# A change to a kernel

A Trainium2 kernel in Tile. Each change is traced through the code before it is run; then its result is given, and at the end why.

## The inputs

From the reference program:

~~~python
D_MODEL = 1024
BATCH = 1
SEQ = 512
DEPTH = 2
MLA_HEADS = 4
MLA_Q_LORA = 384
MLA_KV_LORA = 256
MLA_NOPE_DIM = 128
MLA_ROPE_DIM = 64
MLA_V_DIM = 128
MLA_WIDTH = MLA_HEADS * MLA_V_DIM
ROPE_THETA = 10000.0
Q_BLOCK = 128
MLSTM_HEADS = 4
MLSTM_HEAD_DIM = 64
MLSTM_WIDTH = MLSTM_HEADS * MLSTM_HEAD_DIM
MLSTM_CONV = 5
MLSTM_CHUNK = 64
FNET_GROUPS = 4
FNET_GROUP_DIM = 64
FNET_WIDTH = FNET_GROUPS * FNET_GROUP_DIM
MIX_WIDTH = MLA_WIDTH + MLSTM_WIDTH + FNET_WIDTH
IN_SPLITS = (MLA_Q_LORA, MLA_KV_LORA, MLA_ROPE_DIM, MLSTM_WIDTH, MLSTM_WIDTH, MLSTM_WIDTH, 4 * MLSTM_HEADS, FNET_WIDTH)
D_IN = MLA_Q_LORA + MLA_KV_LORA + MLA_ROPE_DIM + 3 * MLSTM_WIDTH + 4 * MLSTM_HEADS + FNET_WIDTH
D_FF = 2816
PLE_DIM = 256
EPS = 1e-6
kernel_name = 'hybrid_mla_mlstm_fnet_macaron_encoder'
~~~

The reference program's inputs, by name, type and shape:

~~~text
x: float32 [1, 512, 1024]
p: float32 [2, 1, 512, 256]
positions: int32 [1, 512]
ffn1_norm: float32 [2, 1024]
ffn1_w_gate: float32 [2, 1024, 2816]
ffn1_w_up: float32 [2, 1024, 2816]
ffn1_w_down: float32 [2, 2816, 1024]
mix_norm: float32 [2, 1024]
w_in: float32 [2, 1024, 1744]
mla_q_norm: float32 [2, 384]
mla_w_uq: float32 [2, 384, 768]
mla_kv_norm: float32 [2, 256]
mla_w_ukv: float32 [2, 256, 1024]
mlstm_conv_w: float32 [2, 5, 256]
mlstm_conv_b: float32 [2, 256]
mlstm_w_q: float32 [2, 4, 64, 64]
mlstm_w_k: float32 [2, 4, 64, 64]
mlstm_i_bias: float32 [2, 2, 4]
mlstm_f_bias: float32 [2, 2, 4]
mlstm_head_norm: float32 [2, 256]
mlstm_skip: float32 [2, 256]
fnet_w: float32 [2, 4, 64, 64]
fnet_b: float32 [2, 256]
w_out: float32 [2, 1024, 1024]
ffn2_norm: float32 [2, 1024]
ffn2_w_gate: float32 [2, 1024, 2816]
ffn2_w_up: float32 [2, 1024, 2816]
ffn2_w_down: float32 [2, 2816, 1024]
ple_gate_norm: float32 [2, 1024]
ple_w_gate: float32 [2, 1024, 1024]
ple_w_proj: float32 [2, 256, 1024]
ple_post_norm: float32 [2, 1024]
final_norm: float32 [1024]
~~~

## The kernel

This version passes the check below. Parts that the changes do not touch are left out, as marked.

~~~python
import math
from contextlib import ExitStack
import numpy as np
import concourse.bass as bass
import concourse.tile as tile
from concourse import mybir
from concourse._compat import with_exitstack
F32 = mybir.dt.float32
F32R = mybir.dt.float32r
I32 = mybir.dt.int32
AF = mybir.ActivationFunctionType
ALU = mybir.AluOpType
AX = mybir.AxisListType
P = 128
L = 2
D = 1024
T = 512
NT = T // P
NK = D // P
DFF = 2816
NF = DFF // P
QL = 384
KVL = 256
NH = 4
PLE = 256
EPS = 1e-6
HALF = T // 2
NB = HALF + 2
CHUNK = 8 * P
MLA_SCALE = (128 + 64) ** -0.5
_G = {}
# ... lines 32 to 36 left out
GW = _off
NG = L * GW + 8
C_ID = 0
C_ID2 = C_ID + P
C_DFT = C_ID2 + 64
C_INV = C_DFT + 2 * P
C_SGN = C_INV + 1
C_N = C_SGN + 1
TWO_PI = 2.0 * math.pi
# ... lines 46 to 48 left out
CH = {}
_n = 0
def _chunks(name, count):
    global _n
    CH[name] = _n
    _n += count
# ... lines 55 to 68 left out
NCH = _n
@with_exitstack
def trunk(ctx: ExitStack, tc, xT, pT, pos, W, gains, cst, dftc, out):
    nc = tc.nc
    pools = lambda name, bufs, **kw: ctx.enter_context(tc.tile_pool(name=name, bufs=bufs, **kw))
# ... lines 74 to 76 left out
    wp = pools("wp", 3)
    sp = pools("sp", 2)
    ps = pools("ps", 4, space=bass.MemoryType.PSUM)
    def bank(tag="ps"):
        return ps.tile([P, T], F32, tag=tag, name=tag)
    mm = nc.tensor.matmul
    V, S, G = nc.vector, nc.scalar, nc.gpsimd
    gv = cp.tile([P, NG], F32, name="gv")
    nc.scalar.dma_start(gv, gains)
    cs = cp.tile([P, C_N], F32, name="cs")
    ident = cs[:, C_ID:C_ID + P]
    ones = cp.tile([P, 1], F32, name="ones")
    V.memset(ones, 1.0)
    identr = cp.tile([P, P], F32R, name="identr")
    ident2 = cp.tile([P, 64], F32R, name="ident2")
    mask = cp.tile([P, 2 * P], F32R, name="mask")
    def late_constants():
        S.copy(identr, ident)
        S.copy(ident2, cs[:, C_ID2:C_ID2 + 64])
        m = sp.tile([P, T], F32, tag="sq", name="m", bufs=1)[:, 0:2 * P]
        V.memset(m, 0.0)
        for d in range(2):
            b = m[:, d * P:(d + 1) * P]
            sgn = 1 if d == 0 else -1
            G.affine_select(b, b, pattern=[[sgn, P]], compare_op=ALU.is_ge, fill=-1e30, base=0, channel_multiplier=-sgn)
        S.copy(mask, m)
    def gcol(l, name, i=0):
        o, _ = _G[name]
        c = l * GW + o + i
        return gv[:, c:c + 1]
    def lo_of(lo, x, hi):
        V.tensor_tensor(lo, x, hi.bitcast(F32), op=ALU.subtract)
    def split(hi, lo, x):
        S.copy(hi, x)
        lo_of(lo, x, hi)
    ahead = {}
    def stream(l, c, width=CHUNK):
        if (l, c) in ahead:
            return ahead.pop((l, c))
        raw = wp.tile([P, width], F32, tag="wraw", name="wraw", bufs=3)
        nc.sync.dma_start(raw, W[l, c, :, 0:width])
        hi = wp.tile([P, width], F32R, tag="whi", name="whi")
        lo = wp.tile([P, width], F32R, tag="wlo", name="wlo")
        split(hi, lo, raw)
        return hi, lo
    def mm3(o, wh, wl, xh, xl, first, last):
        mm(o, wh, xh, start=first, stop=False)
        mm(o, wh, xl, start=False, stop=False)
        mm(o, wl, xh, start=False, stop=last)
    def rsqrt(y, v, n):
        s = sp.tile([P, n], I32, tag="rs_i", name="rs_i")
        V.tensor_single_scalar(s, v.bitcast(I32), 1, op=ALU.arith_shift_right)
        g = sp.tile([P, n], I32, tag="rs_g", name="rs_g")
        V.tensor_scalar(g, s, -1.0, 1597463007.0, op0=ALU.mult, op1=ALU.add)
        g = g.bitcast(F32)
        for i in range(3):
            a = sp.tile([P, n], F32, tag="rs_a", name="rs_a")
            V.scalar_tensor_tensor(a, g, -0.5, g, op0=ALU.mult, op1=ALU.mult)
            V.tensor_tensor(a, a, v, op=ALU.mult)
            t = y if i == 2 else sp.tile([P, n], F32, tag="rs_y", name="rs_y")
            V.scalar_tensor_tensor(t, a, 1.5, g, op0=ALU.add, op1=ALU.mult)
            g = t
    class Norm:
        def __init__(self, n):
            self.n, self.acc = n, None
        def add(self, x):
            if self.acc is None:
                self.acc = sp.tile([P, T], F32, tag="sqacc", name="sqacc")
                S.activation(self.acc, x, AF.Square)
            else:
                sq = sp.tile([P, T], F32, tag="sq", name="sq", bufs=1)
                S.activation(sq, x, AF.Square)
                V.tensor_tensor(self.acc, self.acc, sq, op=ALU.add)
        def tok(self):
            pt = bank("pm")
            for c in range(NT):
                mm(pt[:, c:c + 1], self.acc[:, c * P:(c + 1) * P], ones, start=True, stop=True)
            var = sp.tile([P, NT], F32, tag="var", name="var")
            V.tensor_scalar(var, pt[:, 0:NT], 1.0 / self.n, EPS, op0=ALU.mult, op1=ALU.add)
            r = sp.tile([P, NT], F32, tag="rtok", name="rtok", bufs=4)
            rsqrt(r, var, NT)
            return r
        def bc(self, r, scale=1.0):
            pb = bank("pm")
            for c in range(NT):
                mm(pb[:, c * P:(c + 1) * P], r[:, c:c + 1].to_broadcast([P, P]), ident, start=True, stop=True)
            rb = sp.tile([P, T], F32, tag="rbc", name="rbc", bufs=3)
            S.activation(rb, pb, AF.Copy, scale=scale)
            return rb
    cosT = cp.tile([P, T], F32, name="cosT")
    sinT = cp.tile([P, T], F32, name="sinT")
    def rope_tables():
        def tile(tag, dt=F32, bufs=None):
            return sp.tile([P, T], dt, tag=tag, name="rope", bufs=bufs)
# ... lines 171 to 178 left out
        V.tensor_scalar(k, k, big, None, op0=ALU.add)
# ... lines 180 to 182 left out
        V.tensor_scalar(k1, k, big1, None, op0=ALU.add)
        V.tensor_scalar(k1, k1, -big1, None, op0=ALU.add)
        k0 = tile("sqacc")
        V.tensor_tensor(k0, k, k1, op=ALU.subtract)
        for m, cc in ((k1, _c1), (k0, _c1), (k1, _c2), (k0, _c2), (k, _c3)):
            V.scalar_tensor_tensor(r, m, -cc, r, op0=ALU.mult, op1=ALU.add)
        V.tensor_scalar(r, r, math.pi, -math.pi, op0=ALU.min, op1=ALU.max)
        sn = tile("sq", bufs=1)
        S.activation(sn, r, AF.Sin)
        S.activation(r, r, AF.Sin, scale=0.5)
        V.tensor_scalar(sinT, sn, cs[:, C_SGN:C_SGN + 1], None, op0=ALU.mult)
        V.tensor_tensor(r, r, r, op=ALU.mult)
        V.tensor_scalar(cosT, r, -2.0, 1.0, op0=ALU.mult, op1=ALU.add)
    h = hp.tile([P, NK, T], F32, name="h")
    class Stage:
        def __init__(self, g):
            self.g, self.norm = g, Norm(D)
            self.hi, self.lo = [None] * NK, [None] * NK
        def chunk(self, m, norm=True):
            xh = xp.tile([P, T], F32R, tag="xh", name="xh", bufs=NK)
            S.activation(xh, h[:, m], AF.Copy, scale=self.g(m))
            xl = xp.tile([P, T], F32R, tag="xl", name="xl", bufs=NK)
            V.scalar_tensor_tensor(xl, h[:, m], self.g(m), xh.bitcast(F32), op0=ALU.mult, op1=ALU.subtract)
            self.hi[m], self.lo[m] = xh, xl
            if norm:
                self.norm.add(h[:, m])
        def finish(self):
            self.rt = self.norm.tok()
            self.rb = self.norm.bc(self.rt)
    def blocks(o, hi, lo, st, base=0):
        for k in range(NK):
            b = slice((base + k) * P, (base + k + 1) * P)
            mm3(o, hi[:, b], lo[:, b], st.hi[k], st.lo[k], k == 0, k == NK - 1)
    def ffn(l, cgu, cd, st, nxt, first=False):
        with tc.tile_pool(name="ap", bufs=2) as ap:
            acts, todo = [], []
            def gated(pg, pu):
                t = ap.tile([P, T], F32, tag="t", name="t")
                V.tensor_tensor(t, pg, st.rb, op=ALU.mult)
                S.activation(t, t, AF.Silu)
                a = ap.tile([P, T], F32, tag="a", name="a")
                V.tensor_tensor(a, pu, t, op=ALU.mult)
                ah = ap.tile([P, T], F32R, tag="ah", name="ah", bufs=NF)
                al = ap.tile([P, T], F32R, tag="al", name="al", bufs=NF)
                split(ah, al, a)
                acts.append((ah, al))
            for f in range(NF):
                ps2 = []
                for i in range(2):
                    wh, wl = stream(l, cgu + 2 * f + i)
                    ps2.append(bank("pm" if i else "ps"))
                    blocks(ps2[i], wh, wl, st)
                todo.append(ps2)
                if f == 1:
                    st.finish()
                if f >= 1:
                    for x in todo:
                        gated(*x)
                    todo = []
                if first and f == 3:
                    late_constants()
                    rope_tables()
            cur, at = None, -1
            for m in range(NK):
                py = bank("pm" if m % 2 else "ps")
                for f in range(NF):
                    b = m * NF + f
                    if b // 8 != at:
                        at = b // 8
                        cur = stream(l, cd + at)
                    c = slice((b % 8) * P, (b % 8 + 1) * P)
                    mm3(py, cur[0][:, c], cur[1][:, c], acts[f][0], acts[f][1], f == 0, f == NF - 1)
                y = ap.tile([P, T], F32, tag="t", name="t")
                V.tensor_tensor(y, py, st.rb, op=ALU.mult)
                V.scalar_tensor_tensor(h[:, m], y, 0.5, h[:, m], op0=ALU.mult, op1=ALU.add)
                nxt.chunk(m)
    def mix(l, st, nxt):
        with tc.tile_pool(name="mp", bufs=1) as mp:
            SLOTS = {"t2": 5, "tm": 3, "w1": 6, "sx": 4, "cx": 4, "m": 6, "hs": 2, "lat": 10}
            def t2(name, tag="t2", dt=F32):
                return mp.tile([P, T], dt, tag=tag, name=name, bufs=SLOTS[tag])
            def pair(name, tag):
                return t2(name + "h", tag, F32R), t2(name + "l", tag, F32R)
            def xpair():
                return (xp.tile([P, T], F32R, tag="xh", name="xh", bufs=NK),
                        xp.tile([P, T], F32R, tag="xl", name="xl", bufs=NK))
            def inT(i, tag="ps"):
                wh, wl = stream(l, CH["inT"] + i)
                pt = bank(tag)
                blocks(pt, wh, wl, st)
                return pt
            ys = [None] * NK
            def tokens(first, n, width):
                per = -(-NK // n)
                pns = [bank() for _ in range(NT)]
                for k in range(NK):
                    if k % per == 0:
                        wh, wl = stream(l, first + k // per, width * min(per, NK - k))
                    b = slice((k % per) * width, (k % per + 1) * width)
                    for c in range(NT):
                        ts = slice(c * P, (c + 1) * P)
                        xh, xl, pn = st.hi[k][:, ts], st.lo[k][:, ts], pns[c][:, 0:width]
                        mm(pn, xh, wh[:, b], start=k == 0, stop=False)
                        mm(pn, xh, wl[:, b], start=False, stop=False)
                        mm(pn, xl, wh[:, b], start=False, stop=k == NK - 1)
                return pns
            va = mp.tile([P, NT, NH, 65], F32, name="va")
            V.memset(va[:, :, :, 64:65], 1.0)
            g16 = mp.tile([P, NT, 16], F32, name="g16")
            o = l * GW + _G["ifb"][0]
            pns = tokens(CH["inN"], 3, 272)
            pmx = [inT(j, "pm") for j in range(2)]
            st.finish()
            for c in range(NT):
                V.scalar_tensor_tensor(g16[:, c], pns[c][:, 256:272], st.rt[:, c:c + 1], gv[:, o:o + 16],
                                       op0=ALU.mult, op1=ALU.add)
                S.activation(va[:, c, :, 0:64], pns[c][:, 0:256].rearrange("p (h d) -> p h d", d=64), AF.Copy,
                             scale=st.rt[:, c:c + 1])
            f8 = g16[:, :, 8:16]
            na = mp.tile([P, NT, 8], F32, name="na")
            V.scalar_tensor_tensor(na, f8, -1.0, f8, op0=ALU.mult, op1=ALU.min)
            S.activation(na, na, AF.Exp)
            S.activation(na, na, AF.Ln, bias=1.0)
            gp = mp.tile([P, NT, 2, 2, 32], F32, name="gp")
            V.memset(gp, 0.0)
            V.tensor_copy(gp[:, :, 0, :, 0:4], g16[:, :, 0:8].rearrange("p c (d h) -> p c d h", d=2))
            for d in range(2):
                V.scalar_tensor_tensor(gp[:, :, 1, d, 0:4], f8[:, :, 4 * d:4 * d + 4], 0.0, na[:, :, 4 * d:4 * d + 4],
                                       op0=ALU.min, op1=ALU.subtract)
            def row(name):
                return t2(name, "w1")[0:64]
            zrow = row("zrow")[:, 0:P]
            V.memset(zrow, 0.0)
            pq = bank("pm")
            for c in range(NT):
                nc.tensor.transpose(pq[:, c * P:(c + 1) * P], gp[:, c].rearrange("p q d h -> p (q d h)"), ident)
            iT, lfT = row("iT"), row("lfT")
            S.copy(iT, pq[0:64])
            V.tensor_copy(lfT, pq[64:128])
            mT, bT = row("mT"), row("bT")
            for d in range(2):
                q = slice(32 * d, 32 * d + 32)
                v = slice(None) if d == 0 else slice(None, None, -1)
                V.tensor_tensor_scan(mT[q, v], lfT[q, v], iT[q, v], 0.0, op0=ALU.add, op1=ALU.max)
                for c in range(NT):
                    bc, lc = bT[q, c * P:(c + 1) * P], lfT[q, c * P:(c + 1) * P]
                    V.tensor_tensor_scan(bc[:, v], zrow[q], lc[:, v], 0.0, op0=ALU.add, op1=ALU.add)
            mprev = mp.tile([64, NT], F32, name="mprev")
            V.memset(mprev, 0.0)
# ... lines 332 to 335 left out
            blm = mp.tile([64, NT], F32, name="blm")
            V.tensor_tensor(blm[0:32], b3[0:32, :, P - 1], m3[0:32, :, P - 1], op=ALU.subtract)
            V.tensor_tensor(blm[32:64], b3[32:64, :, 0], m3[32:64, :, 0], op=ALU.subtract)
            dec = mp.tile([64, NT], F32, name="dec")
            V.tensor_tensor(dec, blm, mprev, op=ALU.add)
            S.activation(dec, dec, AF.Exp)
            qhl = mp.tile([P, T], F32R, name="qhl")
            rhl = mp.tile([P, T], F32R, name="rhl")
            qa, qb = t2("qa"), t2("qb")
            V.tensor_tensor(iT, iT, bT, op=ALU.subtract)
            V.tensor_tensor(bT, bT, mT, op=ALU.subtract)
# ... lines 347 to 350 left out
            for q, z, w in ((qa, iT, blm), (qb[64:128], bT, mprev)):
                V.tensor_tensor(q[0:64].rearrange("p (c t) -> p c t", t=P), z.rearrange("p (c t) -> p c t", t=P),
                                w.unsqueeze(2).to_broadcast([64, NT, P]), op=ALU.add)
            cols = []
            for n, z in ((1, qa), (2, qb)):
                pq = bank("pm")
                w = 64 * n
                for c in range(NT):
                    nc.tensor.transpose(pq[:, c * w:(c + 1) * w], z[0:w, c * P:(c + 1) * P], ident[0:w, 0:w])
                src = pq[:, 0:NT * w].rearrange("p (c a d h) -> p c a d h", a=n, d=2, h=32)[:, :, :, :, 0:4]
                for a in range(n):
                    dst = mp.tile([P, NT, 2, 4], F32, name="col%d%d" % (n, a))
                    S.activation(dst, src[:, :, a], AF.Exp)
                    cols.append(dst)
            wsN, emN, wstN = cols
            pd = bank("pm")
            for j in range(4):
                for e in range(2):
                    r = 32 * (j // 2) + 2 * (j % 2) + e
                    mm(pd[64 * e:64 * e + 64, 4 * j:4 * j + 4], ident[0:64, r:r + 1].to_broadcast([64, 64]), dec,
                       start=True, stop=True)
            decN = mp.tile([P, 4, NT], F32, name="decN")
            V.tensor_copy(decN, pd[:, 0:16].rearrange("p (j c) -> p j c", c=NT))
            xc, xcs, sg = [], [], []
            for j in range(2):
                mx = t2("mx")
                V.tensor_tensor(mx, pmx[j], st.rb, op=ALU.mult)
                acc = t2("cacc")
                V.tensor_scalar(acc, mx, gcol(l, "cw", 2 * 2 + j), None, op0=ALU.mult)
                for i in (0, 1, 3, 4):
                    a, b = max(0, 2 - i), T - max(0, i - 2)
                    V.scalar_tensor_tensor(acc[:, a:b], mx[:, a + i - 2:b + i - 2], gcol(l, "cw", 2 * i + j), acc[:, a:b],
                                           op0=ALU.mult, op1=ALU.add)
                x1 = t2("xc", "sx")
                S.activation(x1, acc, AF.Silu, bias=gcol(l, "cb", j))
                hl = pair("xc", "cx")
                split(hl[0], hl[1], x1)
                V.tensor_scalar(x1, x1, gcol(l, "skip", j), None, op0=ALU.mult)
                xc.append(x1)
                xcs.append(hl)
            swh, swl = stream(l, CH["small"], 768)
            qT, kT, kN = [], [], []
            for j in range(2):
                for i, dst in ((0, qT), (1, kT)):
                    b = slice((2 * i + j) * P, (2 * i + j + 1) * P)
                    pt = bank("pm")
                    mm3(pt, swh[:, b], swl[:, b], xcs[j][0], xcs[j][1], True, True)
                    r = t2("qk", "m")
                    if i == 0:
                        S.activation(r, pt, AF.Copy, scale=0.125)
                    else:
                        S.copy(r, pt)
                    dst.append(r)
                b = slice((2 + j) * P, (3 + j) * P)
                pt = bank("pm")
                for c in range(NT):
                    ts = slice(c * P, (c + 1) * P)
                    mm3(pt[:, ts], xcs[j][0][:, ts], xcs[j][1][:, ts], swh[:, b], swl[:, b], True, True)
                r = t2("kN", "m")
                S.copy(r, pt)
                kN.append(r)
            Cst = [mp.tile([P, NT, 2, 65], F32, name="cst%d" % j) for j in range(2)]
            for d in range(2):
                order = (0, 1, 2) if d == 0 else (3, 2, 1)
                for j in range(2):
                    kw = t2("kw", "tm").rearrange("p (c h e) -> p c h e", c=NT, h=2)
                    V.tensor_tensor(kw, kN[j].rearrange("p (c h e) -> p c h e", c=NT, h=2),
                                    wsN[:, :, d, 2 * j:2 * j + 2].unsqueeze(3).to_broadcast([P, NT, 2, 64]), op=ALU.mult)
                    pu = bank("pm")
                    for i, c in enumerate(order):
                        for e in range(2):
                            mm(pu[64 * e:64 * e + 64, 65 * i:65 * i + 65], kw[:, c, e], va[:, c, 2 * j + e],
                               start=True, stop=True)
                    step = 1 if d == 0 else -1
                    for i, c in enumerate(order):
                        u = pu[:, 65 * i:65 * i + 65]
                        if i == 0:
                            V.tensor_copy(Cst[j][:, c + step, d], u)
                        else:
                            V.scalar_tensor_tensor(Cst[j][:, c + step, d], Cst[j][:, c, d],
                                                   decN[:, 2 * d + j, c:c + 1], u, op0=ALU.mult, op1=ALU.add)
            hs = [t2("hs", "hs") for _ in range(2)]
            for hd in range(NH):
                j, e = hd // 2, hd % 2
                er = slice(64 * e, 64 * e + 64)
                pS = bank("pm")
                for c in range(NT):
                    ts = slice(c * P, (c + 1) * P)
                    mm(pS[:, ts], kT[j][er, ts], qT[j][er, ts], start=True, stop=True)
                hN = mp.tile([P, 2, NT, 65], F32, tag="hN", name="hN", bufs=2)
                for d in range(2):
                    pr = bank("pm")
                    one = ident2[:, 32 * d + hd:32 * d + hd + 1].to_broadcast([P, P])
                    mm(pr, one, rhl, start=True, stop=False)
                    for c in range(NT):
                        ts = slice(c * P, (c + 1) * P)
                        mm(pr[:, ts], qhl[:, ts], one, start=False, stop=False)
                        mm(pr[:, ts], identr, mask[:, d * P:(d + 1) * P], start=False, stop=c == NT - 1)
                    E = t2("E", "tm")
                    S.activation(E, pr, AF.Exp)
                    V.tensor_tensor(E, E, pS, op=ALU.mult)
                    po = bank("pm")
                    for c in range(NT):
                        mm(po[:, 65 * c:65 * c + 65], E[:, c * P:(c + 1) * P], va[:, c, hd], start=True, stop=True)
                    cc = (1, 2, 3) if d == 0 else (0, 1, 2)
                    for c in cc:
                        mm(po[:, 260 + 65 * (c - cc[0]):260 + 65 * (c - cc[0]) + 65], qT[j][er, c * P:(c + 1) * P],
                           Cst[j][er, c, d], start=True, stop=True)
                    ti = t2("ti", "tm")[:, 0:195].rearrange("p (c v) -> p c v", v=65)
                    V.tensor_tensor(ti, po[:, 260:455].rearrange("p (c v) -> p c v", v=65),
                                    wstN[:, cc[0]:cc[0] + 3, d, hd].unsqueeze(2).to_broadcast([P, 3, 65]), op=ALU.mult)
                    pi3 = po[:, 0:260].rearrange("p (c v) -> p c v", v=65)
                    V.tensor_tensor(hN[:, d, cc[0]:cc[0] + 3], pi3[:, cc[0]:cc[0] + 3], ti, op=ALU.add)
                    lone = 0 if d == 0 else 3
                    S.copy(hN[:, d, lone], pi3[:, lone])
                den = sp.tile([P, 2, NT], F32, tag="den", name="den")
                V.scalar_tensor_tensor(den, hN[:, :, :, 64], -1.0, hN[:, :, :, 64], op0=ALU.mult, op1=ALU.max)
                V.tensor_tensor(den, den, emN[:, :, :, hd].rearrange("p c d -> p d c"), op=ALU.max)
                V.reciprocal(den, den)
                V.tensor_tensor(hN[:, :, :, 0:64], hN[:, :, :, 0:64], den.unsqueeze(3).to_broadcast([P, 2, NT, 64]),
                                op=ALU.mult)
                V.tensor_tensor(hs[j].rearrange("p (c e d) -> p c e d", c=NT, e=2)[:, :, e], hN[:, 0, :, 0:64],
                                hN[:, 1, :, 0:64], op=ALU.add)
            zs = [pair("z%d" % i, "lat") for i in range(2)]
            pns = tokens(CH["inF"], 2, 256)
            for c in range(NT):
                pn = pns[c]
                zh, zl = (z[:, (c % 2) * 256:(c % 2 + 1) * 256] for z in zs[c // 2])
                S.activation(zh, pn[:, 0:256], AF.Copy, scale=st.rt[:, c:c + 1])
                V.scalar_tensor_tensor(zl, pn[:, 0:256], st.rt[:, c:c + 1], zh.bitcast(F32),
                                       op0=ALU.mult, op1=ALU.subtract)
            dh, dl = [], []
            for i in range(2):
                raw = wp.tile([P, NT * NB], F32, tag="wraw", name="wraw", bufs=3)
                nc.sync.dma_start(raw, dftc[i])
                a = wp.tile([P, NT * NB], F32R, tag="whi", name="whi")
                b = wp.tile([P, NT * NB], F32R, tag="wlo", name="wlo")
                split(a, b, raw)
                dh.append(a)
                dl.append(b)
            fw = mp.tile([P, 2 * P], F32, name="fw")
            nc.sync.dma_start(fw, W[l, CH["small"], :, 512:768])
            pm = bank()
            for j in range(2):
                for i in range(2):
                    b = slice((2 * j + i) * P, (2 * j + i + 1) * P)
                    mm(pm[:, b], cs[:, C_DFT + i * P:C_DFT + (i + 1) * P], fw[:, j * P:(j + 1) * P], start=True, stop=True)
            mh, ml = pair("m", "lat")
            split(mh, ml, pm)
            for j in range(2):
                E2 = []
                for i in range(2):
                    mb = slice((2 * j + i) * P, (2 * j + i + 1) * P)
                    pu = bank()
                    for c in range(NT):
                        b = slice(c * NB, (c + 1) * NB)
                        zb = slice((c % 2) * 256 + j * P, (c % 2) * 256 + (j + 1) * P)
                        zh, zl = zs[c // 2]
                        mm3(pu[:, 0:NB], zh[:, zb], zl[:, zb], dh[i][:, b], dl[i][:, b], c == 0, c == NT - 1)
                    uh, ul = pair("u", "lat")
                    split(uh[:, 0:NB], ul[:, 0:NB], pu[:, 0:NB])
                    pe = bank()
                    mm3(pe[:, 0:NB], mh[:, mb], ml[:, mb], uh[:, 0:NB], ul[:, 0:NB], True, True)
                    E2.append(pe)
                os = t2("os")
                S.copy(os[:, 0:NB], E2[1][:, 0:NB])
                y = t2("yf")
                fb = gcol(l, "fb", j)
                V.scalar_tensor_tensor(y[:, 0:HALF + 1], E2[0][:, 0:HALF + 1], fb, os[:, 0:HALF + 1],
                                       op0=ALU.add, op1=ALU.subtract)
                V.scalar_tensor_tensor(y[:, T - 1:HALF:-1], E2[0][:, 1:HALF], fb, os[:, 1:HALF],
                                       op0=ALU.add, op1=ALU.add)
                ys[6 + j] = pair("y", "cx")
                split(*ys[6 + j], y)
            def latent(first, n, gname, width, scale=1.0):
                nm = Norm(width)
                fs, out = [], []
                for j in range(n):
                    pt = inT(first + j)
                    f = t2("lat")
                    V.tensor_tensor(f, pt, st.rb, op=ALU.mult)
                    nm.add(f)
                    fs.append(f)
                rb = nm.bc(nm.tok(), scale)
                for j, f in enumerate(fs):
                    V.scalar_tensor_tensor(f, f, gcol(l, gname, j), rb, op0=ALU.mult, op1=ALU.mult)
                    out.append(pair("lat", "lat"))
                    split(*out[j], f)
                return out
            def rope(src):
                rot = t2("rot")
                for q in range(4):
                    nc.scalar.dma_start(rot[32 * q:32 * q + 32], src[32 * (q ^ 1):32 * (q ^ 1) + 32])
                V.tensor_tensor(src, src, cosT, op=ALU.mult)
                V.tensor_tensor(rot, rot, sinT, op=ALU.mult)
                V.tensor_tensor(src, src, rot, op=ALU.add)
                hl = pair("rope", "w1")
                split(*hl, src)
                return hl
            ck = latent(4, 2, "kvn", KVL)
            pt = inT(6)
            kr = t2("kr")
            V.tensor_tensor(kr, pt, st.rb, op=ALU.mult)
            krh, krl = rope(kr)
            cq = latent(7, 3, "qn", QL, MLA_SCALE)
            for j in range(2):
                pt = inT(2 + j)
                s = t2("sg", "sx")
                V.tensor_tensor(s, pt, st.rb, op=ALU.mult)
                S.activation(s, s, AF.Sigmoid)
                sg.append(s)
            for j in range(2):
                h4 = hs[j].rearrange("p (g d) -> p g d", d=64)
                hv = t2("hv", "tm")
                S.activation(hv, hs[j], AF.Square)
                ssq = sp.tile([P, 2 * NT], F32, tag="ssq", name="ssq")
                V.tensor_reduce(ssq, hv.rearrange("p (g d) -> p g d", d=64), axis=AX.X, op=ALU.add)
                V.tensor_scalar(ssq, ssq, 1.0 / 64, EPS, op0=ALU.mult, op1=ALU.add)
                rr = sp.tile([P, 2 * NT], F32, tag="rr", name="rr")
                rsqrt(rr, ssq, 2 * NT)
                V.tensor_tensor(h4, h4, rr.unsqueeze(2).to_broadcast([P, 2 * NT, 64]), op=ALU.mult)
                pt = bank("pm")
                for c in range(NT):
                    nc.tensor.transpose(pt[:, c * P:(c + 1) * P], hs[j][:, c * P:(c + 1) * P], ident)
                y = t2("ym", "tm")
                V.scalar_tensor_tensor(y, pt, gcol(l, "hn", j), xc[j], op0=ALU.mult, op1=ALU.add)
                V.tensor_tensor(y, y, sg[j], op=ALU.mult)
                ys[4 + j] = pair("y", "sx")
                split(*ys[4 + j], y)
            def up(wh, wl, base, src):
                pt = bank()
                for j in range(len(src)):
                    b = slice((base + j) * P, (base + j + 1) * P)
                    mm3(pt, wh[:, b], wl[:, b], src[j][0], src[j][1], j == 0, j == len(src) - 1)
                return pt
            def ups(hd):
                wh, wl = stream(l, CH["ukq"] + hd, 640)
                k, q = xpair(), xpair()
                split(*k, up(wh, wl, 0, ck))
                split(*q, up(wh, wl, 2, cq))
                return k, q
            def rotary():
                wh, wl = stream(l, CH["uqr"], 768)
                for i in range(2):
                    f = t2("f")
                    S.copy(f, up(wh, wl, 3 * i, cq))
                    yield rope(f)
            def values():
                wh, wl = stream(l, CH["ukvv"])
                for c in range(NT):
                    pt = bank()
                    ts = slice(c * P, (c + 1) * P)
                    for j in range(2):
                        b = slice(j * T, (j + 1) * T)
                        mm3(pt, ck[j][0][:, ts], ck[j][1][:, ts], wh[:, b], wl[:, b], j == 0, j == 1)
                    v = xpair()
                    split(*v, pt)
                    yield v
            def scores(hd, k, q):
# ... lines 610 to 612 left out
                for c in range(NT):
# ... lines 614 to 620 left out
                    mx = sp.tile([P, 1], F32, tag="mxs", name="mxs", bufs=4)
                    V.tensor_reduce(mx, pS, axis=AX.X, op=ALU.max, negate=True)
                    pr = t2("prob", "m")
                    sm = sp.tile([P, 1], F32, tag="sms", name="sms", bufs=4)
                    S.activation(pr, pS, AF.Exp, bias=mx, accum_out=sm)
                    V.reciprocal(sm, sm)
                    dg = mp.tile([P, P], F32, tag="dg", name="dg", bufs=NT)
# ... lines 628 to 652 left out
            for m in range(NK):
                wh, wl = stream(l, CH["out"] + m)
                po = bank("pm" if m % 2 else "ps")
                ks = (6, 7, 4, 5, 0, 1, 2, 3)
                for i, k in enumerate(ks):
                    b = slice(k * P, (k + 1) * P)
                    mm3(po, wh[:, b], wl[:, b], ys[k][0], ys[k][1], i == 0, i == NK - 1)
                V.tensor_tensor(h[:, m], h[:, m], po, op=ALU.add)
                nxt.chunk(m)
    def ple(l, st, nxt):
        with tc.tile_pool(name="pp", bufs=2) as pp:
            raw = wp.tile([P, 2 * T], F32, tag="wraw", name="wraw", bufs=3)
            nc.sync.dma_start(raw, pT[l])
            ph = wp.tile([P, 2 * T], F32R, tag="whi", name="whi")
            pl = wp.tile([P, 2 * T], F32R, tag="wlo", name="wlo")
            split(ph, pl, raw)
            nm = Norm(D)
            es = []
            wj = None
            for m in range(NK):
                if m % 4 == 0:
                    wj = stream(l, CH["proj"] + m // 4)
                pe = bank("pm" if m % 2 else "ps")
                for j in range(2):
                    b = slice((2 * (m % 4) + j) * P, (2 * (m % 4) + j + 1) * P)
                    mm3(pe, wj[0][:, b], wj[1][:, b], ph[:, j * T:(j + 1) * T], pl[:, j * T:(j + 1) * T], j == 0, j == 1)
                e = pp.tile([P, T], F32, tag="e", name="e", bufs=NK)
                S.copy(e, pe)
                nm.add(e)
                es.append(e)
            st.finish()
            rb = nm.bc(nm.tok())
            for m in range(NK):
                V.scalar_tensor_tensor(es[m], es[m], gcol(l, "post", m), rb, op0=ALU.mult, op1=ALU.mult)
            for m in range(NK):
                gh, gl = stream(l, CH["gate"] + m)
                pg = bank("pm" if m % 2 else "ps")
                blocks(pg, gh, gl, st)
                t = pp.tile([P, T], F32, tag="t", name="t")
                V.tensor_tensor(t, pg, st.rb, op=ALU.mult)
                s = pp.tile([P, T], F32, tag="s", name="s")
                S.activation(s, t, AF.Sigmoid)
                V.tensor_tensor(s, s, es[m], op=ALU.mult)
                V.tensor_tensor(h[:, m], h[:, m], s, op=ALU.add)
                nxt(m)
    def stage(l, name):
        return Stage(lambda m: gcol(l, name, m))
    st = stage(0, "ffn1")
    for m in range(NK):
        nc.scalar.dma_start(h[:, m], xT[:, m])
        st.chunk(m, norm=False)
        if m in (0, 2, 4):
            c = CH["f1gu"] + m // 2
            ahead[0, c] = stream(0, c)
    nc.scalar.dma_start(cs, cst)
    for m in range(NK):
        st.norm.add(h[:, m])
    for l in range(L):
        s_mix, s_f2, s_pl = stage(l, "mix"), stage(l, "ffn2"), stage(l, "pleg")
        ffn(l, CH["f1gu"], CH["f1d"], st, s_mix, l == 0)
        mix(l, s_mix, s_f2)
        ffn(l, CH["f2gu"], CH["f2d"], s_f2, s_pl)
        if l + 1 < L:
            st = stage(l + 1, "ffn1")
            ple(l, s_pl, st.chunk)
        else:
            nm = Norm(D)
            ple(l, s_pl, lambda m: nm.add(h[:, m]))
            rb = nm.bc(nm.tok())
            for m in range(NK):
                V.scalar_tensor_tensor(h[:, m], h[:, m], gv[:, L * GW + m:L * GW + m + 1], rb, op0=ALU.mult, op1=ALU.mult)
                (nc.sync if m % 2 else nc.scalar).dma_start(out[:, m], h[:, m])
def _lhs(w):
    k, m = w.shape
    return w.reshape(k // P, P, m // P, P).transpose(2, 1, 0, 3).reshape(m // P, P, k)
def _rhs(w):
    k, n = w.shape
    return w.reshape(k // P, P, n).transpose(1, 0, 2).reshape(P, -1)
def _cols(v):
    return v.reshape(-1, P).T
def _pack(a):
    W = np.zeros((L, NCH, P, CHUNK), np.float32)
    gains = np.zeros((P, NG), np.float32)
    for l in range(L):
        def put(name, i, blk):
            W[l, CH[name] + i, :, :blk.shape[1]] = blk
# ... lines 739 to 748 left out
        cq, ckv, kr, mx, mv, mo, mif, fin = (w[:, o[i]:o[i + 1]] for i in range(8))
# ... lines 750 to 753 left out
        tiles = _lhs(np.concatenate([mx, mo, ckv, kr, kr, cq], 1))
        for i in range(10):
            put("inT", i, tiles[i])
# ... lines 757 to 794 left out
def _constants():
    cst = np.zeros((P, C_N), np.float64)
    cst[:, C_ID:C_ID + P] = np.eye(P)
    cst[:, C_ID2:C_ID2 + 64] = np.tile(np.eye(64), (2, 1))
# ... lines 799 to 811 left out
def kernel(**inputs):
# ... lines 813 to 826 left out
    args = [nc.dram_tensor(f"in_{n}", v.shape, mybir.dt.from_np(v.dtype), kind="ExternalInput").ap()
            for n, v in arrays.items()]
    args.append(nc.dram_tensor("out_0", (P, NK, T), F32, kind="ExternalOutput").ap())
# ... lines 830 to 835 left out
~~~

## The check

Each version is built for the chip and then run in the instruction-level simulator with its race detector on. The run must end, and the outputs must be finite and agree with the reference within bounds. A version can fail by a data race, a semaphore race, a deadlock, NaN or inf, wrong values, a read of memory that it has not written, or a refusal by the build. The simulator fills memory that was never written with NaN and refuses most reads of bytes that still belong to an earlier tile. Tile gives a tile its slot at its first write; tiles of one tag take their slots in the order in which the code first writes them, while other ready work may be reordered; a deadlock over slots is found when the kernel is built.

## Change 1, to the kernel above

~~~diff
--- before.py
+++ after.py
@@ -206,8 +206,9 @@
             self.hi[m], self.lo[m] = xh, xl
             if norm:
                 self.norm.add(h[:, m])
-        def finish(self):
+        def tok(self):
             self.rt = self.norm.tok()
+        def bc(self):
             self.rb = self.norm.bc(self.rt)
     def blocks(o, hi, lo, st, base=0):
         for k in range(NK):
@@ -216,6 +217,7 @@
     def ffn(l, cgu, cd, st, nxt, first=False):
         with tc.tile_pool(name="ap", bufs=2) as ap:
             acts, todo = [], []
+            ready = 2 if first else 0
             def gated(pg, pu):
                 t = ap.tile([P, T], F32, tag="t", name="t")
                 V.tensor_tensor(t, pg, st.rb, op=ALU.mult)
@@ -232,10 +234,12 @@
                     wh, wl = stream(l, cgu + 2 * f + i)
                     ps2.append(bank("pm" if i else "ps"))
                     blocks(ps2[i], wh, wl, st)
+                    if 2 * f + i == ready:
+                        st.tok()
+                    if 2 * f + i == ready + 1:
+                        st.bc()
                 todo.append(ps2)
-                if f == 1:
-                    st.finish()
-                if f >= 1:
+                if 2 * f + 1 > ready:
                     for x in todo:
                         gated(*x)
                     todo = []
@@ -272,7 +276,7 @@
                 blocks(pt, wh, wl, st)
                 return pt
             ys = [None] * NK
-            def tokens(first, n, width):
+            def tokens(first, n, width, after=()):
                 per = -(-NK // n)
                 pns = [bank() for _ in range(NT)]
                 for k in range(NK):
@@ -285,19 +289,21 @@
                         mm(pn, xh, wh[:, b], start=k == 0, stop=False)
                         mm(pn, xh, wl[:, b], start=False, stop=False)
                         mm(pn, xl, wh[:, b], start=False, stop=k == NK - 1)
+                    if k in after:
+                        after[k]()
                 return pns
             va = mp.tile([P, NT, NH, 65], F32, name="va")
             V.memset(va[:, :, :, 64:65], 1.0)
             g16 = mp.tile([P, NT, 16], F32, name="g16")
             o = l * GW + _G["ifb"][0]
-            pns = tokens(CH["inN"], 3, 272)
+            pns = tokens(CH["inN"], 3, 272, {3: st.tok, 6: st.bc})
             pmx = [inT(j, "pm") for j in range(2)]
-            st.finish()
             for c in range(NT):
                 V.scalar_tensor_tensor(g16[:, c], pns[c][:, 256:272], st.rt[:, c:c + 1], gv[:, o:o + 16],
                                        op0=ALU.mult, op1=ALU.add)
                 S.activation(va[:, c, :, 0:64], pns[c][:, 0:256].rearrange("p (h d) -> p h d", d=64), AF.Copy,
                              scale=st.rt[:, c:c + 1])
+            plat = [inT(4), inT(5)]
             f8 = g16[:, :, 8:16]
             na = mp.tile([P, NT, 8], F32, name="na")
             V.scalar_tensor_tensor(na, f8, -1.0, f8, op0=ALU.mult, op1=ALU.min)
@@ -318,7 +324,7 @@
                 nc.tensor.transpose(pq[:, c * P:(c + 1) * P], gp[:, c].rearrange("p q d h -> p (q d h)"), ident)
             iT, lfT = row("iT"), row("lfT")
             S.copy(iT, pq[0:64])
-            V.tensor_copy(lfT, pq[64:128])
+            S.copy(lfT, pq[64:128])
             mT, bT = row("mT"), row("bT")
             for d in range(2):
                 q = slice(32 * d, 32 * d + 32)
@@ -371,6 +377,7 @@
                        start=True, stop=True)
             decN = mp.tile([P, 4, NT], F32, name="decN")
             V.tensor_copy(decN, pd[:, 0:16].rearrange("p (j c) -> p j c", c=NT))
+            plat += [inT(6), inT(7)]
             xc, xcs, sg = [], [], []
             for j in range(2):
                 mx = t2("mx")
@@ -409,6 +416,37 @@
                 r = t2("kN", "m")
                 S.copy(r, pt)
                 kN.append(r)
+            def latent_in(pts, width):
+                nm, fs = Norm(width), []
+                for pt in pts:
+                    f = t2("lat")
+                    V.tensor_tensor(f, pt, st.rb, op=ALU.mult)
+                    nm.add(f)
+                    fs.append(f)
+                return nm, fs
+            def latent_out(fs, rb, gname):
+                out = []
+                for j, f in enumerate(fs):
+                    V.scalar_tensor_tensor(f, f, gcol(l, gname, j), rb, op0=ALU.mult, op1=ALU.mult)
+                    out.append(pair("lat", "lat"))
+                    split(*out[j], f)
+                return out
+            def rope(src):
+                rot = t2("rot")
+                for q in range(4):
+                    nc.scalar.dma_start(rot[32 * q:32 * q + 32], src[32 * (q ^ 1):32 * (q ^ 1) + 32])
+                V.tensor_tensor(src, src, cosT, op=ALU.mult)
+                V.tensor_tensor(rot, rot, sinT, op=ALU.mult)
+                V.tensor_tensor(src, src, rot, op=ALU.add)
+                hl = pair("rope", "w1")
+                split(*hl, src)
+                return hl
+            nk, fk = latent_in(plat[0:2], KVL)
+            rk = nk.tok()
+            kr = t2("kr")
+            V.tensor_tensor(kr, plat[2], st.rb, op=ALU.mult)
+            krh, krl = rope(kr)
+            ck = latent_out(fk, nk.bc(rk), "kvn")
             Cst = [mp.tile([P, NT, 2, 65], F32, name="cst%d" % j) for j in range(2)]
             for d in range(2):
                 order = (0, 1, 2) if d == 0 else (3, 2, 1)
@@ -445,7 +483,7 @@
                     for c in range(NT):
                         ts = slice(c * P, (c + 1) * P)
                         mm(pr[:, ts], qhl[:, ts], one, start=False, stop=False)
-                        mm(pr[:, ts], identr, mask[:, d * P:(d + 1) * P], start=False, stop=c == NT - 1)
+                    mm(pr, identr, mask[:, d * P:(d + 1) * P].unsqueeze(1).to_broadcast([P, NT, P]), start=False, stop=True)
                     E = t2("E", "tm")
                     S.activation(E, pr, AF.Exp)
                     V.tensor_tensor(E, E, pS, op=ALU.mult)
@@ -472,9 +510,17 @@
                 V.tensor_tensor(hs[j].rearrange("p (c e d) -> p c e d", c=NT, e=2)[:, :, e], hN[:, 0, :, 0:64],
                                 hN[:, 1, :, 0:64], op=ALU.add)
             zs = [pair("z%d" % i, "lat") for i in range(2)]
-            pns = tokens(CH["inF"], 2, 256)
+            wf = [stream(l, CH["inF"] + i) for i in range(2)]
             for c in range(NT):
-                pn = pns[c]
+                pn = bank()
+                ts = slice(c * P, (c + 1) * P)
+                for k in range(NK):
+                    b = slice((k % 4) * 256, (k % 4 + 1) * 256)
+                    wh, wl = wf[k // 4]
+                    xh, xl = st.hi[k][:, ts], st.lo[k][:, ts]
+                    mm(pn[:, 0:256], xh, wh[:, b], start=k == 0, stop=False)
+                    mm(pn[:, 0:256], xh, wl[:, b], start=False, stop=False)
+                    mm(pn[:, 0:256], xl, wh[:, b], start=False, stop=k == NK - 1)
                 zh, zl = (z[:, (c % 2) * 256:(c % 2 + 1) * 256] for z in zs[c // 2])
                 S.activation(zh, pn[:, 0:256], AF.Copy, scale=st.rt[:, c:c + 1])
                 V.scalar_tensor_tensor(zl, pn[:, 0:256], st.rt[:, c:c + 1], zh.bitcast(F32),
@@ -495,7 +541,7 @@
                 for i in range(2):
                     b = slice((2 * j + i) * P, (2 * j + i + 1) * P)
                     mm(pm[:, b], cs[:, C_DFT + i * P:C_DFT + (i + 1) * P], fw[:, j * P:(j + 1) * P], start=True, stop=True)
-            mh, ml = pair("m", "lat")
+            mh, ml = pair("m", "w1")
             split(mh, ml, pm)
             for j in range(2):
                 E2 = []
@@ -507,7 +553,7 @@
                         zb = slice((c % 2) * 256 + j * P, (c % 2) * 256 + (j + 1) * P)
                         zh, zl = zs[c // 2]
                         mm3(pu[:, 0:NB], zh[:, zb], zl[:, zb], dh[i][:, b], dl[i][:, b], c == 0, c == NT - 1)
-                    uh, ul = pair("u", "lat")
+                    uh, ul = pair("u", "w1")
                     split(uh[:, 0:NB], ul[:, 0:NB], pu[:, 0:NB])
                     pe = bank()
                     mm3(pe[:, 0:NB], mh[:, mb], ml[:, mb], uh[:, 0:NB], ul[:, 0:NB], True, True)
@@ -522,43 +568,17 @@
                                        op0=ALU.add, op1=ALU.add)
                 ys[6 + j] = pair("y", "cx")
                 split(*ys[6 + j], y)
-            def latent(first, n, gname, width, scale=1.0):
-                nm = Norm(width)
-                fs, out = [], []
-                for j in range(n):
-                    pt = inT(first + j)
-                    f = t2("lat")
-                    V.tensor_tensor(f, pt, st.rb, op=ALU.mult)
-                    nm.add(f)
-                    fs.append(f)
-                rb = nm.bc(nm.tok(), scale)
-                for j, f in enumerate(fs):
-                    V.scalar_tensor_tensor(f, f, gcol(l, gname, j), rb, op0=ALU.mult, op1=ALU.mult)
-                    out.append(pair("lat", "lat"))
-                    split(*out[j], f)
-                return out
-            def rope(src):
-                rot = t2("rot")
-                for q in range(4):
-                    nc.scalar.dma_start(rot[32 * q:32 * q + 32], src[32 * (q ^ 1):32 * (q ^ 1) + 32])
-                V.tensor_tensor(src, src, cosT, op=ALU.mult)
-                V.tensor_tensor(rot, rot, sinT, op=ALU.mult)
-                V.tensor_tensor(src, src, rot, op=ALU.add)
-                hl = pair("rope", "w1")
-                split(*hl, src)
-                return hl
-            ck = latent(4, 2, "kvn", KVL)
-            pt = inT(6)
-            kr = t2("kr")
-            V.tensor_tensor(kr, pt, st.rb, op=ALU.mult)
-            krh, krl = rope(kr)
-            cq = latent(7, 3, "qn", QL, MLA_SCALE)
+            plat += [inT(8), inT(9)]
+            nq, fq = latent_in(plat[3:6], QL)
+            po = [inT(2)]
+            rq = nq.tok()
+            po += [inT(3)]
             for j in range(2):
-                pt = inT(2 + j)
                 s = t2("sg", "sx")
-                V.tensor_tensor(s, pt, st.rb, op=ALU.mult)
+                V.tensor_tensor(s, po[j], st.rb, op=ALU.mult)
                 S.activation(s, s, AF.Sigmoid)
                 sg.append(s)
+            cq = latent_out(fq, nq.bc(rq, MLA_SCALE), "qn")
             for j in range(2):
                 h4 = hs[j].rearrange("p (g d) -> p g d", d=64)
                 hv = t2("hv", "tm")
@@ -676,25 +696,31 @@
                 for j in range(2):
                     b = slice((2 * (m % 4) + j) * P, (2 * (m % 4) + j + 1) * P)
                     mm3(pe, wj[0][:, b], wj[1][:, b], ph[:, j * T:(j + 1) * T], pl[:, j * T:(j + 1) * T], j == 0, j == 1)
+                if m == 3:
+                    st.tok()
+                if m == 6:
+                    st.bc()
                 e = pp.tile([P, T], F32, tag="e", name="e", bufs=NK)
                 S.copy(e, pe)
                 nm.add(e)
                 es.append(e)
-            st.finish()
-            rb = nm.bc(nm.tok())
-            for m in range(NK):
-                V.scalar_tensor_tensor(es[m], es[m], gcol(l, "post", m), rb, op0=ALU.mult, op1=ALU.mult)
+            pgs = []
             for m in range(NK):
                 gh, gl = stream(l, CH["gate"] + m)
-                pg = bank("pm" if m % 2 else "ps")
-                blocks(pg, gh, gl, st)
-                t = pp.tile([P, T], F32, tag="t", name="t")
-                V.tensor_tensor(t, pg, st.rb, op=ALU.mult)
-                s = pp.tile([P, T], F32, tag="s", name="s")
-                S.activation(s, t, AF.Sigmoid)
-                V.tensor_tensor(s, s, es[m], op=ALU.mult)
-                V.tensor_tensor(h[:, m], h[:, m], s, op=ALU.add)
-                nxt(m)
+                pgs.append(bank("pm" if m % 2 else "ps"))
+                blocks(pgs[m], gh, gl, st)
+                if m == 0:
+                    r = nm.tok()
+                if m == 1:
+                    rb = nm.bc(r)
+                for i in ((), (0, 1), (m,))[min(m, 2)]:
+                    V.scalar_tensor_tensor(es[i], es[i], gcol(l, "post", i), rb, op0=ALU.mult, op1=ALU.mult)
+                    t = pp.tile([P, T], F32, tag="t", name="t")
+                    V.tensor_tensor(t, pgs[i], st.rb, op=ALU.mult)
+                    S.activation(t, t, AF.Sigmoid)
+                    V.tensor_tensor(t, t, es[i], op=ALU.mult)
+                    V.tensor_tensor(h[:, i], h[:, i], t, op=ALU.add)
+                    nxt(i)
     def stage(l, name):
         return Stage(lambda m: gcol(l, name, m))
     st = stage(0, "ffn1")
~~~

### Trace

1. The diff in order.
- `Stage.finish` splits into `tok` and `bc`.
- `ffn` calls them at `ready` and `ready + 1`, and gates on `2 * f + 1 > ready`.
- `tokens` gains `after`.
- `plat` holds inT(4..7) in tag "ps".
- `lfT` is copied by ScalarE.
- The kv latent and the `kr` rope move ahead of `Cst`.
- The mask product becomes one matmul with a broadcast moving operand.
- The inF product runs token block by token block.
- The pairs "m" and "u" move from "lat" to "w1".
- The q latent is split around inT(2) and inT(3).
- `ple` defers its gate consumers and drops tile `s`.

2. ffn trips. With `first`, `ready` is 2. At f=0 the tests see 0 and 1, and `1 > 2` is false, so the pair stays in `todo`. At f=1, i=0 gives tok, i=1 gives bc, and `3 > 2` gates both pairs. Otherwise `ready` is 0: tok and bc fall in f=0 and `1 > 0` gates at once. At f=21 nothing repeats. Tag "pm" holds at most two products plus the tok or bc bank, out of four. `st.rb` is therefore assigned before any `gated`. All eight norm additions were written by the previous stage, or by the `st.norm.add` loop before layer 0.

3. tokens trips. `per` is 3 for n=3, and k runs 0..7, so `{3: st.tok, 6: st.bc}` fires each once. With `after=()`, `k in after` is false and no indexing happens. Does the tok product disturb an open group in pns? It uses tag "pm" and the groups sit in four "ps" banks, so a start flag there clears another bank only. `st.rt` exists before the `g16` line reads it.

4. PSUM slots for plat. Four pns fill "ps". inT(4) and inT(5) take slots that the `g16` and `va` reads release, and those reads need only `st.rt`. inT(6) and inT(7) make four held. Up to `latent_in(plat[0:2], KVL)` every `bank` call in between names "pm", so nothing else asks for "ps". Then plat[0..2] are read, and plat[3] stays held across the heads and the FNet part.

5. Can three remaining "ps" slots carry FNet? Each `pn` is evacuated into zs and released. `pm` goes after `split(mh, ml, pm)`. For one j the peak is pe0, pu, pe1: three, plus plat[3] makes four. If slots were handed out strictly in rotation, pn3 would wait for plat[3], whose read writes a "t2" tile ordered after `os` and `yf`; that would be a cycle.
The old code tests this: in "lat" it wrote four zs tiles, two of m, then u pairs. By rotation the third u pair would land on z0h and z0l, which later j=1 products still read. It built, so slots come from whichever are free. The peak of four fits. Then inT(8) and inT(9) bring three held, `latent_in(plat[3:6], QL)` frees them, and po takes two.

6. Tag "lat", 10 slots. `t2("lat")` passes a name only, so f lives in tag "t2". "lat" carries ck 4, then zs 4, making 8; zs is done before cq needs 6, and 4 + 6 = 10. Exactly full, as ck and cq were before.

7. Tag "t2", 5 slots. fk takes 2, kr 1, rot 1: four, with mx and cacc finished. fk is freed in `latent_out`. Later os and yf, then fq 3. It fits.

8. Tag "w1", 6 slots. The rows zrow, iT, lfT, mT and bT end with the qa and qb computation. krh and krl take 2 for long, m 2, u 2: six. The second u pair waits for the matmul that reads the first, and that product depends on nothing behind it. Afterwards rotary needs 4 beside kr's 2, six again, with m and u gone.

9. Weight slots, 3 each. wf holds two hi/lo pairs through c=3. The first dft tile takes the third and the second waits for wf, whose last reader precedes it and needs no dft data. The wf chunk layout `(k % 4) * 256` inside chunk `k // 4` matches the old per=4, width=256, and 1024 columns equal CHUNK. inT(8) uses the slot beside dh, or a freed one. The `swh` pair is read only through kN, before wf.

10. Norm storage. "sqacc" has 2: in mix, st's acc ends at tok before nk, then nq. In ple, st's acc ends at m=3 beside nm's; the next stage's acc begins at `nxt(0)`, after `r = nm.tok()`. "rtok" has 4 and "rbc" 3: st, nk and nq fit.

11. `S.copy(lfT, pq[64:128])`: fp32, PSUM to SBUF, on an engine allowed to read PSUM. Source start 64 and destination start 0 are quadrant starts, as for the VectorE copy it replaces. Both pq readers are now one engine.

12. The mask matmul. `mask[...].unsqueeze(1).to_broadcast([P, NT, P])` gives steps 0 and 1 with counts 4 and 128: 512 moving columns against the 512 of `pr`, one 2 KiB bank, within the Trainium skill's TensorE limit. Column 128c+t receives mask[:, t], what the four old calls added. The group opened with `mm(pr, one, rhl, start=True, ...)` over the whole bank, so every bit is set and the product accumulates. Dim 0 of the operand is still the partition row. Out is 2-D while moving is 3-D; nothing printed shows whether the builder compares ranks or element counts. A zero-step fp32r moving operand already occurs in `qhl[:, ts], one`.

13. Latent values. kv: tok, then bc with scale 1, gains "kvn". q: bc with MLA_SCALE, gains "qn". plat indices 0..5 map to tiles 4,5 | 6 | 7,8,9, matching ckv, kr, cq in `_lhs(np.concatenate([mx, mo, ckv, kr, kr, cq], 1))`. po[0], po[1] are tiles 2 and 3. All st.hi reads precede `ups`, so "xh" can be recycled as before. The rope DMA reads src before VectorE overwrites it; the overlap is tracked on tiles.

14. ple. m=0 gives `()`, m=1 gives (0, 1), m=7 gives (7,). Each es[i] is scaled once, after `rb`. `st.bc` at m=6 precedes all uses. Two gate banks waiting plus tok and bc fit both tags. The next stage's xh writes wait for st's last blocks, but those blocks need only the `t` products, not xh. In-place Sigmoid on t is elementwise.

15. Unseen parts: scores and weighted are partly left out; whether they name `latent` or `po` cannot be read, and no printed line suggests it.

16. Nothing found fails. The riskiest access is plat[3] held in "ps" through FNet, closed by the three-bank peak of E2 and pu; the next is the 3-D moving mask operand, closed by its 512 columns on `pr`. The forecast is a pass.

Verdict before the run: it passes the check (chance of passing: 86 in 100).

### Result

The version passed the check.

## Why change 1 passed

A near version deadlocked:

~~~text
DeadlockException: Deadlock detected!
Tile ps_3334 (needed by I-3344, InstMatmult from kernel.py::289) is waiting for a slot of tag 'ps' (without tag= or offset=, a tile's tag is its name) of pool 'ps' (bufs=4); all of that tag's slots are held by ps_2764, ps_2795, ps_2908, ps_2939.
Tile whi_3462 (needed by I-3464, InstTensorCopy from kernel.py::110) is waiting for a slot of tag 'whi' (without tag= or offset=, a tile's tag is its name) of pool 'wp' (bufs=3); all of that tag's slots are held by whi_3340, whi_3394, whi_3456.
[cut]
~~~

From that version to this one:

~~~diff
--- before.py
+++ after.py
@@ -417,4 +417,35 @@
                 S.copy(r, pt)
                 kN.append(r)
+            def latent_in(pts, width):
+                nm, fs = Norm(width), []
+                for pt in pts:
+                    f = t2("lat")
+                    V.tensor_tensor(f, pt, st.rb, op=ALU.mult)
+                    nm.add(f)
+                    fs.append(f)
+                return nm, fs
+            def latent_out(fs, rb, gname):
+                out = []
+                for j, f in enumerate(fs):
+                    V.scalar_tensor_tensor(f, f, gcol(l, gname, j), rb, op0=ALU.mult, op1=ALU.mult)
+                    out.append(pair("lat", "lat"))
+                    split(*out[j], f)
+                return out
+            def rope(src):
+                rot = t2("rot")
+                for q in range(4):
+                    nc.scalar.dma_start(rot[32 * q:32 * q + 32], src[32 * (q ^ 1):32 * (q ^ 1) + 32])
+                V.tensor_tensor(src, src, cosT, op=ALU.mult)
+                V.tensor_tensor(rot, rot, sinT, op=ALU.mult)
+                V.tensor_tensor(src, src, rot, op=ALU.add)
+                hl = pair("rope", "w1")
+                split(*hl, src)
+                return hl
+            nk, fk = latent_in(plat[0:2], KVL)
+            rk = nk.tok()
+            kr = t2("kr")
+            V.tensor_tensor(kr, plat[2], st.rb, op=ALU.mult)
+            krh, krl = rope(kr)
+            ck = latent_out(fk, nk.bc(rk), "kvn")
             Cst = [mp.tile([P, NT, 2, 65], F32, name="cst%d" % j) for j in range(2)]
             for d in range(2):
@@ -480,7 +511,15 @@
                                 hN[:, 1, :, 0:64], op=ALU.add)
             zs = [pair("z%d" % i, "lat") for i in range(2)]
-            pns = tokens(CH["inF"], 2, 256)
+            wf = [stream(l, CH["inF"] + i) for i in range(2)]
             for c in range(NT):
-                pn = pns[c]
+                pn = bank()
+                ts = slice(c * P, (c + 1) * P)
+                for k in range(NK):
+                    b = slice((k % 4) * 256, (k % 4 + 1) * 256)
+                    wh, wl = wf[k // 4]
+                    xh, xl = st.hi[k][:, ts], st.lo[k][:, ts]
+                    mm(pn[:, 0:256], xh, wh[:, b], start=k == 0, stop=False)
+                    mm(pn[:, 0:256], xh, wl[:, b], start=False, stop=False)
+                    mm(pn[:, 0:256], xl, wh[:, b], start=False, stop=k == NK - 1)
                 zh, zl = (z[:, (c % 2) * 256:(c % 2 + 1) * 256] for z in zs[c // 2])
                 S.activation(zh, pn[:, 0:256], AF.Copy, scale=st.rt[:, c:c + 1])
@@ -503,5 +542,5 @@
                     b = slice((2 * j + i) * P, (2 * j + i + 1) * P)
                     mm(pm[:, b], cs[:, C_DFT + i * P:C_DFT + (i + 1) * P], fw[:, j * P:(j + 1) * P], start=True, stop=True)
-            mh, ml = pair("m", "lat")
+            mh, ml = pair("m", "w1")
             split(mh, ml, pm)
             for j in range(2):
@@ -515,5 +554,5 @@
                         zh, zl = zs[c // 2]
                         mm3(pu[:, 0:NB], zh[:, zb], zl[:, zb], dh[i][:, b], dl[i][:, b], c == 0, c == NT - 1)
-                    uh, ul = pair("u", "lat")
+                    uh, ul = pair("u", "w1")
                     split(uh[:, 0:NB], ul[:, 0:NB], pu[:, 0:NB])
                     pe = bank()
@@ -530,37 +569,5 @@
                 ys[6 + j] = pair("y", "cx")
                 split(*ys[6 + j], y)
-            def latent_in(pts, width):
-                nm, fs = Norm(width), []
-                for pt in pts:
-                    f = t2("lat")
-                    V.tensor_tensor(f, pt, st.rb, op=ALU.mult)
-                    nm.add(f)
-                    fs.append(f)
-                return nm, fs
-            def latent_out(fs, rb, gname):
-                out = []
-                for j, f in enumerate(fs):
-                    V.scalar_tensor_tensor(f, f, gcol(l, gname, j), rb, op0=ALU.mult, op1=ALU.mult)
-                    out.append(pair("lat", "lat"))
-                    split(*out[j], f)
-                return out
-            def rope(src):
-                rot = t2("rot")
-                for q in range(4):
-                    nc.scalar.dma_start(rot[32 * q:32 * q + 32], src[32 * (q ^ 1):32 * (q ^ 1) + 32])
-                V.tensor_tensor(src, src, cosT, op=ALU.mult)
-                V.tensor_tensor(rot, rot, sinT, op=ALU.mult)
-                V.tensor_tensor(src, src, rot, op=ALU.add)
-                hl = pair("rope", "w1")
-                split(*hl, src)
-                return hl
-            nk, fk = latent_in(plat[0:2], KVL)
-            plat += [inT(8)]
-            rk = nk.tok()
-            plat += [inT(9)]
-            kr = t2("kr")
-            V.tensor_tensor(kr, plat[2], st.rb, op=ALU.mult)
-            krh, krl = rope(kr)
-            ck = latent_out(fk, nk.bc(rk), "kvn")
+            plat += [inT(8), inT(9)]
             nq, fq = latent_in(plat[3:6], QL)
             po = [inT(2)]
~~~

Tag "ps" has 4 slots, and it could most easily have broken there. `plat = [inT(4), inT(5)]` and `plat += [inT(6), inT(7)]` hold all four until something reads them. The near version first read them in `latent_in(plat[0:2], KVL)`, written after the FNet part, while `tokens(CH["inF"], 2, 256)` in front of it asks for four more. The message shows it: ps_3334 waits and four older ps tiles, likely plat[0] to plat[3], hold every slot. The whi_3462 line is likely the knock-on: its three holders are likely the two inF chunks and the first DFT tile, whose readers are stuck.

Here `nk, fk = latent_in(plat[0:2], KVL)` and `V.tensor_tensor(kr, plat[2], ...)` stand before `Cst`, where every request since inT(7) names "pm". Only plat[3] stays held across FNet. `pn = bank()` inside the loop can run in one slot, and pe0, pu and pe1 need at most three beside plat[3]. Moving the reads alone would leave three slots for the four banks of `tokens` (not run).

ck now occupies 4 "lat" slots before zs, so "m" and "u" go to "w1": 2 for kr, 2 for m and 2 for u make 6 of 6. The deciding rule is in the message (a tile waits while all its tag's slots are held) and in the check's rule on first-write order.

On a chip. No chip run of this version is shown, and a pass in the simulator leaves that open.

The trace in hindsight. The forecast was right. Steps 4 and 5 decided it: three plat banks are read before FNet, one remains, and the peak beside it is three. Step 5's choice of free slots over strict rotation was inferred from the old "lat" use, and the message's wording, "all of that tag's slots are held by", fits it. The pass settles for the builder and simulator step 12's doubt: a 3-D moving operand of 4 × 128 = 512 columns against the 2-D `pr` is accepted. It also settles step 15's doubt on the left-out scores and weighted lines as far as the check reaches. Step 8's count of "w1" rows rests partly on left-out lines among the row computations.

To carry over. When matmul outputs are issued early and held in a shared PSUM tag, count the slots they keep at every later request of that tag before their last reader. For a helper that opens several banks at once, count them against what is left.
